# A change to a kernel

A Trainium2 kernel in Tile for eight cores. Each change is traced through the code before it is run; then its result is given, and at the end why.

## The inputs

From the reference program:

~~~python
D_MODEL = 2048
BATCH = 1
SEQ = 512
DEPTH = 1
HEAD_DIM = 64
N_HEADS_A = 16
N_HEADS_B = 16
N_KV_B = 2
REP_B = N_HEADS_B // N_KV_B
D_A = N_HEADS_A * HEAD_DIM
D_B = N_HEADS_B * HEAD_DIM
D_KV_B = N_KV_B * HEAD_DIM
D_MIX = D_A + D_B
IN_COLS = 3 * D_A + D_B + 2 * D_KV_B
N_ALIBI = N_HEADS_A + N_HEADS_B
DILATED_CFG = ((128, 1), (512, 4), (2048, 16))
SWA_WINDOW = 128
BLK = 128
D_FF = -(-(8 * D_MODEL) // (3 * 256)) * 256
EPS = 1e-6
kernel_name = "hybrid_dilated_swa_sink_alibi"
_drawn_inputs = setup_float32
def setup_float32(seed: int = 0) -> dict:
    key = jax.random.key(0)
    ks = jax.random.split(key, 12)
    f32 = jnp.float32
    x = jax.random.normal(ks[0], (BATCH, SEQ, D_MODEL), f32)
    attn_norm = 1.0 + 0.05 * jax.random.normal(ks[1], (DEPTH, D_MODEL), f32)
    w_in = jax.random.normal(ks[2], (DEPTH, D_MODEL, IN_COLS), f32) * D_MODEL ** -0.5
    sinks = 0.5 * jax.random.normal(ks[3], (DEPTH, N_HEADS_B), f32)
    out_norm_a = 1.0 + 0.05 * jax.random.normal(ks[4], (DEPTH, D_A), f32)
    out_norm_b = 1.0 + 0.05 * jax.random.normal(ks[5], (DEPTH, D_B), f32)
    w_out = jax.random.normal(ks[6], (DEPTH, D_MIX, D_MODEL), f32) * D_MIX ** -0.5
    ffn_norm = 1.0 + 0.05 * jax.random.normal(ks[7], (DEPTH, D_MODEL), f32)
    w_gate = jax.random.normal(ks[8], (DEPTH, D_MODEL, D_FF), f32) * D_MODEL ** -0.5
    w_up = jax.random.normal(ks[9], (DEPTH, D_MODEL, D_FF), f32) * D_MODEL ** -0.5
    w_down = jax.random.normal(ks[10], (DEPTH, D_FF, D_MODEL), f32) * D_FF ** -0.5
    final_norm = 1.0 + 0.05 * jax.random.normal(ks[11], (D_MODEL,), f32)
    return {"x": x, "attn_norm": attn_norm, "w_in": w_in, "sinks": sinks,
            "out_norm_a": out_norm_a, "out_norm_b": out_norm_b, "w_out": w_out,
            "ffn_norm": ffn_norm, "w_gate": w_gate, "w_up": w_up, "w_down": w_down,
            "final_norm": final_norm}
def setup_float32(seed=0):
    import zlib
    import numpy as np
    out = dict(_drawn_inputs(seed))
    spreads = {}
    factors = {}
    for name, (base, spread) in spreads.items():
        noise = np.random.default_rng([zlib.crc32(name.encode()), seed]).standard_normal(out[name].shape)
        drawn = base * np.exp(spread * noise) if base else spread * noise
        out[name] = __import__('jax').numpy.asarray(drawn.astype(out[name].dtype))
    for name, factor in factors.items():
        out[name] = (out[name] * factor).astype(out[name].dtype)
    return out
def setup_inputs():
    return {k: jnp.asarray(v).astype(jnp.bfloat16) for k, v in setup_float32(0).items()}
~~~

## The kernel

This version passes the check below. Parts that the changes do not touch are left out, as marked.

~~~python
import contextlib
import numpy as np
from concourse import mybir
import concourse.bass as bass
from concourse.masks import make_identity
ALL = ("core_a", "core_b", "hbm")
BF = mybir.dt.bfloat16
F32 = mybir.dt.float32
ACT = mybir.ActivationFunctionType
ALU = mybir.AluOpType
AX = mybir.AxisListType
ET = mybir.EngineType
EPS = 1e-6
NEG = -1e30
D = 2048
# ... lines 16 to 27 left out
def tables():
# ... lines 29 to 31 left out
    mult = ((dist <= 128).astype(np.float64) + (dist % 4 == 0) + (dist % 16 == 0)) * (dist >= 0)
    lnm = np.where(mult > 0, np.log(np.maximum(mult, 1e-9)), NEG).astype(np.float32)
# ... lines 34 to 37 left out
    return lnm, np.broadcast_to(sl[:, None, :], (8, 128, 4)).astype(np.float32).copy()
def weave(dense, light):
    n, m = len(dense), len(light)
    i = 0
    for j, f in enumerate(light):
        f()
        upto = (j + 1) * n // m
        while i < upto:
            dense[i]()
            i += 1
    while i < n:
        dense[i]()
        i += 1
def kernel(tc, ins, outs):
    nc = tc.nc
    G = [list(range(8))]
    x = ins["x"][0]
    w_in = ins["w_in"][0]
    out = outs[0][0]
    lnm_np, sl_np = tables()
    lnm_d = nc.inline_tensor(lnm_np, name="lnm")
    sl_d = nc.inline_tensor(sl_np, name="slopes")
    def after(later, earlier):
# ... lines 61 to 67 stand in the diff
        attn = attn_cm.__enter__()
        psum = st.enter_context(tc.psum_pool(name="ps", bufs=1))
        early_cm = tc.sbuf_pool(name="early", bufs=1)
        early = early_cm.__enter__()
        nbufs = {"mm": 3, "S": 2, "PT": 2, "po": 1}
        def bank(tag, shape, dt=F32):
            return psum.tile(shape, dt, tag=tag, name=tag, bufs=nbufs[tag])
        GX = pool.tile([128, 8, 1040], BF, name="GX")
        GK = pool.tile([128, 8, 192], BF, name="GK")
# ... lines 77 to 87 stand in the diff
            sem = sems.pop(0)
            inc = cc.remote_dma_broadcast_einops(dst.bitcast(F32), src.bitcast(F32), remote_sem=sem, repeat=pattern,
                                                 sizes=sizes)
# ... lines 91 to 120 stand in the diff
            nc.sync.dma_start(out=wkv[:, 8 * kc:8 * kc + 8, :], in_=wv[:, 8 * kc:8 * kc + 8, 4096:4352])
# ... lines 122 to 137 stand in the diff
                    d = nc.sync.dma_start(out=w[:, 8 * q:8 * q + 8, :],
# ... lines 139 to 144 stand in the diff
        make_identity(nc, idf[:])
        onf = pool.tile([128, 128], F32, name="onf")
        nc.vector.memset(onf[:], 1.0)
        onb = pool.tile([128, 1], BF, name="onb")
        nc.vector.memset(onb[:], 1.0)
        mhalf = pool.tile([128, 4], F32, name="mhalf")
        nc.vector.memset(mhalf[:], -0.5)
        gc = pool.tile([128, 20], F32, name="gc")
        def rstd_from(dst, src, n):
            w = int(np.prod(dst.shape[1:]))
            nc.gpsimd.tensor_scalar(out=dst, in0=src, scalar1=1.0 / n, scalar2=EPS, op0=ALU.mult, op1=ALU.add)
            nc.gpsimd.tensor_tensor(out=dst, in0=dst, in1=mhalf[:, 0:w], op=ALU.pow)
        def bc_rows(dst, rstd, n):
            ps = bank("S", [128, 128 * n])
            for t in range(n):
                dg = rot.tile([128, 128], F32, name="dg")
                nc.vector.tensor_scalar(out=dg[:], in0=idf[:], scalar1=rstd[:, t:t + 1], scalar2=None, op0=ALU.mult)
                nc.tensor.matmul(ps[:, t * 128:(t + 1) * 128], onf[:], dg[:], start=True, stop=True)
            nc.scalar.copy(out=dst, in_=ps[:])
        nc.gpsimd.iota(dist, pattern=[[-1, 512]], base=384, channel_multiplier=1,
                       allow_small_or_imprecise_dtypes=True)
# ... lines 166 to 174 stand in the diff
                                        op0=ALU.mult)
                nc.gpsimd.affine_select(out=mB[h][:], in_=mB[h][:], compare_op=ALU.is_ge, fill=NEG, base=128,
# ... lines 177 to 183 stand in the diff
        qTb, kTb = [attn.tile([128, 512], BF, name=n) for n in ("qTb", "kTb")]
        vB = attn.tile([128, 256], BF, name="vB")
        acc = {}
        def x_tr(kc, hf):
            def f():
                tp = bank("PT", [128, 4, 256], BF)
                for k in range(4):
                    for t in range(2):
                        nc.tensor.transpose(tp[:, k, t * 128:(t + 1) * 128],
                                            xs[:, 2 * hf + t, (4 * kc + k) * 128:(4 * kc + k + 1) * 128], idb[:])
# ... lines 194 to 214 stand in the diff
                    acc["qk"], acc["v"] = bank("mm", [128, 2, 256]), bank("mm", [128, 2, 128])
                qk, v = acc["qk"], acc["v"]
                for k in range(4 * kc, 4 * kc + 4):
                    r = xT[:, k, 256 * hf:256 * hf + 256]
                    nc.tensor.matmul(qk[:, 0, :], wA[0][:, k, :], r, start=k == 0, stop=k == 15, skip_group_check=True)
                    nc.tensor.matmul(qk[:, 1, :], wA[1][:, k, :], r, start=False, stop=k == 15, skip_group_check=True)
                    for t in range(2):
                        nc.tensor.matmul(v[:, t, :], xT[:, k, 256 * hf + t * 128:256 * hf + (t + 1) * 128],
                                         wA[2][:, k, :], start=(k == 0 and t == 0), stop=k == 15,
# ... lines 224 to 230 stand in the diff
                    for t in range(2):
                        nc.scalar.mul(vA[:, 256 * hf + t * 128:256 * hf + (t + 1) * 128], v[:, t, :],
                                      rstd1[:, 2 * hf + t:2 * hf + t + 1])
            return f
        wkk = early.tile([128, 16, 2, 64], BF, name="wkk")
        wvv = early.tile([128, 16, 64], BF, name="wvv")
        xTo = early.tile([128, 16, 128], BF, name="xTo")
        skv = attn.tile([128, 192], BF, name="skv")
        def kv_prep():
            gpid = nc.gpsimd.partition_id()
            grp = gpid // 4
            tl = gpid % 4
            for kc in range(2):
                ks = slice(8 * kc, 8 * kc + 8)
                for dup in range(2):
                    nc.gpsimd.tensor_copy(out=wkk[:, ks, dup, :], in_=wkv[:, ks, bass.ds(grp * 64, 64)])
                nc.gpsimd.tensor_copy(out=wvv[:, ks, :], in_=wkv[:, ks, bass.ds(grp * 64 + 128, 64)])
                nc.gpsimd.tensor_copy(out=xTo[:, ks, :], in_=xT[:, ks, bass.ds(tl * 128, 128)])
        def kv_mm():
            ps = bank("mm", [128, 192])
            for k in range(16):
                nc.tensor.matmul(ps[:, 0:128], wkk[:, k, :, :].rearrange("p a b -> p (a b)"), xTo[:, k, :],
                                 start=k == 0, stop=k == 15, skip_group_check=True)
                nc.tensor.matmul(ps[:, 128:192], xTo[:, k, :], wvv[:, k, :], start=False, stop=k == 15,
                                 skip_group_check=True)
            nc.vector.tensor_copy(out=skv[:], in_=ps[:])
            bcast(GK[:], skv[:], "R p f -> S p R f")
        def kv_take():
            grp = nc.vector.partition_id() // 4
            nc.vector.tensor_tensor(out=kTb[:].rearrange("p (t f) -> p t f", t=4), in0=GK[:, bass.ds(grp * 4, 4), 0:128],
                                    in1=r1bc[:].rearrange("p (t f) -> p t f", t=4), op=ALU.mult)
            nc.vector.tensor_tensor(out=vB[:].rearrange("p (t f) -> p t f", t=4), in0=GK[:, bass.ds(grp * 4, 4), 128:192],
                                    in1=rstd1[:].unsqueeze(2).to_broadcast([128, 4, 64]), op=ALU.mult)
        def q_b(c, hf):
            def f():
                if c == 0:
                    acc["qb"] = bank("mm", [128, 256])
                for k in range(8 * c, 8 * c + 8):
                    nc.tensor.matmul(acc["qb"][:], wA[3][:, k, :], xT[:, k, 256 * hf:256 * hf + 256], start=k == 0,
                                     stop=k == 15)
                if c == 1:
                    hs = slice(256 * hf, 256 * hf + 256)
                    nc.vector.scalar_tensor_tensor(out=qTb[:, hs], in0=acc["qb"][:], scalar=0.125, in1=r1bc[:, hs],
                                                   op0=ALU.mult, op1=ALU.mult)
            return f
        trig = {}
        def attention(is_a, hf):
            q, k, v = (qT, kT, vA) if is_a else (qTb, kTb, vB)
            go, gcol = (0, 16) if is_a else (520, 17)
            st8 = {}
            def s1(t):
                def f():
# ... lines 283 to 312 stand in the diff
                    k0, nb, nk, Ps = st8[t]
                    pt = bank("PT", [128, 2, nk], BF)
                    for h in range(2):
                        for b in range(nb):
                            nc.tensor.transpose(pt[:, h, b * 128:(b + 1) * 128], Ps[h][:, b * 128:(b + 1) * 128], idb[:])
                    pts = attn.tile([128, 2, 512], BF, name="pts", bufs=2)
                    nc.vector.tensor_copy(out=pts[:, 0, 0:nk], in_=pt[:, 0, :])
                    nc.scalar.copy(out=pts[:, 1, 0:nk], in_=pt[:, 1, :])
                    st8[t] = (k0, nb, pts)
                return f
            def s3(t):
                def f():
                    k0, nb, pts = st8[t]
                    if t % 2 == 0:
                        st8["sq"] = attn.tile([128, 256], BF, name="sq", bufs=2)
                        st8["sd"] = attn.tile([128, 2, 130], BF, name="sd", bufs=4)
                    sq, sd = st8["sq"], st8["sd"]
                    po = bank("po", [128, 128])
                    for h in range(2):
                        hp = slice(64 * h, 64 * h + 64)
                        for b in range(nb):
                            kb = k0 + b
                            vv = (v[:, kb * 128 + 64 * h:kb * 128 + 64 * h + 64] if is_a
                                  else v[:, kb * 64:kb * 64 + 64])
                            nc.tensor.matmul(po[hp, :], vv, pts[:, h, b * 128:(b + 1) * 128], start=b == 0,
                                             stop=b == nb - 1)
                    i = t % 2
                    nc.scalar.activation(out=sq[:, 128 * i:128 * i + 128], in_=po[:], func=ACT.Square)
                    nc.vector.tensor_scalar(out=sd[:, i, 0:128], in0=po[:], scalar1=gc[:, gcol:gcol + 1], scalar2=None,
                                            op0=ALU.mult)
                return f
            def s4():
                sq, sd = st8["sq"], st8["sd"]
                pq = bank("S", [128, 2])
                for i in range(2):
                    nc.tensor.matmul(pq[:, i:i + 1], sq[:, 128 * i:128 * i + 128], onb[:], start=True, stop=True)
                nc.scalar.copy(out=sd[:, :, 128:130].bitcast(F32).rearrange("p t o -> p (t o)"), in_=pq[:])
# ... lines 350 to 358 stand in the diff
                def f():
                    if i == 0:
                        st8[t] = bank("mm", [128, 2, 256])
                    for r in range(8):
                        o = 520 * i + 130 * t
# ... lines 364 to 402 stand in the diff
            for t in (2 * hf, 2 * hf + 1):
                nc.vector.reduce_sum(out=rstd2[:, t:t + 1],
                                     in_=G2[:, :, t, 256:258].bitcast(F32).rearrange("p r o -> p (r o)"), axis=AX.X)
            ts = slice(2 * hf, 2 * hf + 2)
            rstd_from(rstd2[:, ts], rstd2[:, ts], D)
            bc_rows(r2bc[:, hf, :], rstd2[:, ts], 2)
        def up(j, hf, lp, wr):
            st8 = {}
            def rhs(k):
                return G2[:, k // 2, 2 * hf:2 * hf + 2, (k % 2) * 128:(k % 2) * 128 + 128]
            def mm(i, k0):
                def f():
                    if i == 0 and k0 == 0:
                        st8["p"] = bank("mm", [128, 2, 256] if j < 5 else [128, 1, 256])
                    w = wr if j == 5 else wgu[("w_gate", "w_up")[i], j // 2]
                    for k in range(k0, k0 + 8):
                        lw = w[:, k, :] if j == 5 else w[:, k, (j % 2) * 128:(j % 2) * 128 + 128]
                        nc.tensor.matmul(st8["p"][:, i, :].rearrange("p (t f) -> p t f", t=2), lw, rhs(k),
                                         start=k == 0, stop=k == 15)
                return f
            def fin():
                p = st8["p"]
                n = 128 if j < 5 else 64
                sl = lp.tile([128, 256], BF, name="sl")
                ac = lp.tile([128, 256], BF, name="ac", bufs=3)
                hs = slice(256 * hf, 256 * hf + 256)
# ... lines 429 to 443 left out
                else:
                    bcast(AR[:, :, hs], ac[0:64], "R (a b) f -> S (R a) b f", {"a": 16, "b": 4})
            ps = [mm(0, 0), mm(0, 8)] + ([mm(1, 0), mm(1, 8)] if j < 5 else [])
            last = ps.pop()
            return ps + [lambda: (last(), fin())]
        s3 = pool.tile([128, 4, 258], BF, name="s3")
        rf = pool.tile([128, 4], F32, name="rf")
        def down(t, lp, wd):
            pd = bank("mm", [128, 256])
            ts = slice(t * 128, (t + 1) * 128)
            for j in range(5):
                for r in range(8):
                    nc.tensor.matmul(pd[:], AC[:, j, r, ts], wd[:, j, r, :], start=(j == 0 and r == 0), stop=False)
            for b in range(4):
                nc.tensor.matmul(pd[:], AR[:, b, ts], wd[:, 5, b, :], start=False, stop=b == 3)
            x2 = lp.tile([128, 256], F32, name="x2")
            nc.vector.tensor_tensor(out=x2[:], in0=pd[:], in1=x1[:, t, :], op=ALU.add)
            junk = rot.tile([128, 1024], BF, name="junk", bufs=2)
            nc.scalar.activation(out=junk[:, 0:256], in_=x2[:], func=ACT.Square, accum_out=s3[:, t, 256:258].bitcast(F32))
            nc.vector.tensor_tensor(out=s3[:, t, 0:256], in0=x2[:], in1=gf[:], op=ALU.mult)
            bcast(GX[:, :, 258 * t:258 * t + 258], s3[:, t, :], "R p f -> S p R f")
        def finish(t, lp):
            nc.vector.reduce_sum(out=rf[:, t:t + 1],
                                 in_=GX[:, :, 258 * t + 256:258 * t + 258].bitcast(F32).rearrange("p r o -> p (r o)"),
                                 axis=AX.X)
            rstd_from(rf[:, t:t + 1], rf[:, t:t + 1], D)
            ot = lp.tile([128, 8, 256], BF, name="ot")
# ... lines 471 to 541 stand in the diff
~~~

## The check

Each version is built for the chip and then run in the instruction-level simulator with its race detector on. The run must end, and the outputs must be finite and agree with the reference within bounds. A version can fail by a data race, a semaphore race, a deadlock, NaN or inf, wrong values, a read of memory that it has not written, or a refusal by the build. The simulator fills memory that was never written with NaN and refuses most reads of bytes that still belong to an earlier tile. Tile gives a tile its slot at its first write; tiles of one tag take their slots in the order in which the code first writes them, while other ready work may be reordered; a deadlock over slots is found when the kernel is built.

## Change 1, to the kernel above

~~~diff
--- before.py
+++ after.py
@@ -61,7 +61,7 @@
         tc.add_manual_dep(later.ins, earlier.ins.name,
                           mybir.DependencyInfo(mybir.DependencyClass.Sync, mybir.DependencyReason.DATA), reason="order")
     with contextlib.ExitStack() as st:
-        st.enter_context(tc.manual_schedule(engines={ET.PE}))
+        st.enter_context(tc.manual_schedule(engines={ET.PE, ET.DVE, ET.Activation, ET.Pool, ET.SP}))
         pool = st.enter_context(tc.sbuf_pool(name="sb", bufs=1))
         rot = st.enter_context(tc.sbuf_pool(name="rot", bufs=3))
         attn_cm = tc.sbuf_pool(name="attn", bufs=1, side="right")
@@ -77,11 +77,14 @@
         G2 = pool.tile([128, 8, 4, 258], BF, name="G2")
         AC = pool.tile([128, 5, 8, 512], BF, name="AC")
         AR = pool.tile([128, 4, 512], BF, name="AR")
-        flat = AC[:].rearrange("p j r f -> p (j r f)")
-        xs = flat[:, 0:8192].rearrange("p (t d) -> p t d", t=4)
-        xT = flat[:, 8192:16384].rearrange("p (k s) -> p k s", k=16)
+        wd = pool.tile([128, 6, 8, 256], BF, name="wd")
+        wdf = wd[:].rearrange("p j r f -> p (j r f)")
+        xs = wdf[:, 0:8192].rearrange("p (t d) -> p t d", t=4)
+        wkv = wdf[:, 8192:12288].rearrange("p (k c) -> p k c", k=16)
+        xT = AC[:].rearrange("p j r f -> p (j r f)")[:, 0:8192].rearrange("p (k s) -> p k s", k=16)
+        g2f = G2[:].rearrange("p r t f -> p (r t f)")
         cc = st.enter_context(
-            tc.collective(replica_groups=G, shared_outs=[t[:] for t in (GX, GK, G2, AC, AR)], sems=23)
+            tc.collective(replica_groups=G, shared_outs=[t[:] for t in (GX, GK, G2, AC, AR)], sems=25)
         )
         sems = list(cc.sems)
         def bcast(dst, src, pattern, sizes=None):
@@ -91,30 +94,37 @@
             trig = cc.last_trigger
             cc.wait_inc(sem, inc, acquire=[dst])
             return trig
-        pid = nc.sync.partition_id()
         xv = x.rearrange("(t p) d -> p t d", p=128)
-        wA = [early.tile([128, 16, 128], BF, name=f"wA{i}") for i in range(4)]
-        wkv = flat[:, 16384:20480].rearrange("p (k c) -> p k c", k=16)
+        wA = [g2f[:, 2048 * i:2048 * i + 2048].rearrange("p (k c) -> p k c", k=16) for i in range(3)]
+        wA.append(early.tile([128, 16, 128], BF, name="wqb")[:])
         wv = w_in.rearrange("(k p) c -> p k c", p=128)
         gains = early.tile([20, 128], BF, name="gains")
         aux = AR[:].rearrange("p b f -> p (b f)").bitcast(F32)
         lnm, dist = aux[:, 0:512], aux[:, 512:1024]
         slc = pool.tile([128, 4], F32, name="slc")
         snk = pool.tile([128, 2], BF, name="snk")
-        for kc in range(4):
+        def ld_x0(kc):
             nc.sync.dma_start(out=xs[:, 0:2, kc * 512:(kc + 1) * 512], in_=xv[:, 0:2, kc * 512:(kc + 1) * 512])
-            if kc == 0:
-                nc.scalar.dma_start(out=gains[0:16, :], in_=ins["attn_norm"][0].rearrange("(k p) -> k p", p=128))
-                nc.scalar.dma_start(out=gains[16:17, :], in_=ins["out_norm_a"][:, :])
-                nc.scalar.dma_start(out=gains[17:18, :], in_=ins["out_norm_b"][:, :])
-                nc.scalar.dma_start(out=gains[18:20, :], in_=ins["ffn_norm"][0].rearrange("(k p) -> k p", p=128))
+        def ld_wa(kc):
             for i in range(3):
                 nc.sync.dma_start(out=wA[i][:, 4 * kc:4 * kc + 4, :],
                                   in_=wv[:, 4 * kc:4 * kc + 4, bass.ds(pid * 128 + 1024 * i, 128)])
-            if kc == 1:
-                nc.sync.dma_start(out=lnm, in_=lnm_d[:, :])
-                nc.sync.dma_start(out=slc[:], in_=sl_d[bass.ds(pid, 1), :, :].rearrange("o p f -> (o p) f"))
-                nc.sync.dma_start(out=snk[:], in_=ins["sinks"][:, :].to_broadcast([128, 2]))
+        ld_x0(0)
+        nc.scalar.dma_start(out=gains[0:16, :], in_=ins["attn_norm"][0].rearrange("(k p) -> k p", p=128))
+        nc.scalar.dma_start(out=gains[16:17, :], in_=ins["out_norm_a"][:, :])
+        nc.scalar.dma_start(out=gains[17:18, :], in_=ins["out_norm_b"][:, :])
+        nc.scalar.dma_start(out=gains[18:20, :], in_=ins["ffn_norm"][0].rearrange("(k p) -> k p", p=128))
+        pid = nc.sync.partition_id()
+        ld_wa(0)
+        ld_x0(1)
+        ld_wa(1)
+        ld_x0(2)
+        ld_x0(3)
+        ld_wa(2)
+        ld_wa(3)
+        nc.sync.dma_start(out=lnm, in_=lnm_d[:, :])
+        nc.sync.dma_start(out=slc[:], in_=sl_d[bass.ds(pid, 1), :, :].rearrange("o p f -> (o p) f"))
+        nc.sync.dma_start(out=snk[:], in_=ins["sinks"][:, :].to_broadcast([128, 2]))
         for kc in range(2):
             nc.sync.dma_start(out=xs[:, 2:4, kc * 1024:(kc + 1) * 1024], in_=xv[:, 2:4, kc * 1024:(kc + 1) * 1024])
         for kc in range(2):
@@ -122,16 +132,19 @@
         for kc in range(2):
             nc.sync.dma_start(out=wA[3][:, 8 * kc:8 * kc + 8, :],
                               in_=wv[:, 8 * kc:8 * kc + 8, bass.ds(pid * 128 + 3072, 128)])
+        wo = pool.tile([128, 16, 256], BF, name="wo")
         xo = pool.tile([128, 4, 256], BF, name="xo")
-        nc.sync.dma_start(out=xo[:], in_=xv[:, :, bass.ds(pid * 256, 256)])
-        wo = pool.tile([128, 16, 256], BF, name="wo")
-        nc.sync.dma_start(out=wo[:], in_=ins["w_out"][0].rearrange("(k p) c -> p k c", p=128))
         gf = pool.tile([128, 256], BF, name="gf")
-        nc.sync.dma_start(out=gf[:], in_=ins["final_norm"][:].rearrange("(o c) -> o c", o=1).to_broadcast([128, 256]))
+        def ld_wo():
+            for q in range(2):
+                nc.sync.dma_start(out=wo[:, 8 * q:8 * q + 8, :],
+                                  in_=ins["w_out"][0].rearrange("(k p) c -> p k c", p=128)[:, 8 * q:8 * q + 8, :])
+            nc.sync.dma_start(out=xo[:], in_=xv[:, :, bass.ds(pid * 256, 256)])
+            nc.sync.dma_start(out=gf[:], in_=ins["final_norm"][:].rearrange("(o c) -> o c", o=1).to_broadcast([128, 256]))
         wgu = {}
-        def load_up_block(b, p, gate=None):
+        def load_up_block(b, p, gate, names=("w_gate", "w_up")):
             lo, hi = 256 * b, min(704, 256 * b + 256)
-            for n in ("w_gate", "w_up"):
+            for n in names:
                 w = p.tile([128, 16, hi - lo], BF, name=f"{n}{b}", bufs=1)
                 wgu[n, b] = w
                 for q in range(2):
@@ -139,6 +152,8 @@
                                           in_=ins[n][0].rearrange("(k p) c -> p k c", p=128)[:, 8 * q:8 * q + 8, lo:hi])
                     if gate is not None:
                         after(d, gate)
+        warm = pool.tile([128, 512], BF, name="warm")
+        nc.vector.memset(warm[:], 0.5)
         idb = pool.tile([128, 128], BF, name="idb")
         make_identity(nc, idb[:])
         idf = pool.tile([128, 128], F32, name="idf")
@@ -166,9 +181,14 @@
         mA = [attn.tile([128, 512], F32, name=f"mA{h}") for h in range(2)]
         mB = [attn.tile([128, 256], F32, name=f"mB{h}") for h in range(2)]
         nsk = pool.tile([128, 2], F32, name="nsk")
+        LB0 = [attn.tile([128, 129], F32, name=f"LBz{h}") for h in range(2)]
+        LB = [[attn.tile([128, 257], F32, name=f"LB{h}{i}") for i in range(2)] for h in range(2)]
         def biases():
             nc.vector.tensor_scalar(out=nsk[:], in0=snk[:], scalar1=-1.0, scalar2=None, op0=ALU.mult)
             for h in range(2):
+                nc.vector.tensor_copy(out=LB0[h][:, 128:129], in_=nsk[:, h:h + 1])
+                for i in range(2):
+                    nc.vector.tensor_copy(out=LB[h][i][:, 256:257], in_=nsk[:, h:h + 1])
                 nc.vector.scalar_tensor_tensor(out=mA[h][:], in0=dist, scalar=slc[:, h:h + 1], in1=lnm,
                                                op0=ALU.mult, op1=ALU.add)
                 nc.gpsimd.tensor_scalar(out=mB[h][:], in0=dist[:, 256:512], scalar1=slc[:, 2 + h:3 + h], scalar2=None,
@@ -177,7 +197,7 @@
                                         pattern=[[-1, 256]], channel_multiplier=1)
                 nc.gpsimd.affine_select(out=mB[h][:], in_=mB[h][:], compare_op=ALU.is_ge, fill=NEG, base=-1,
                                         pattern=[[1, 256]], channel_multiplier=-1)
-        ssq = pool.tile([128, 4, 2], F32, name="ssq")
+        ssq = pool.tile([128, 4, 4], F32, name="ssq")
         rstd1 = pool.tile([128, 4], F32, name="rstd1")
         r1bc = attn.tile([128, 512], F32, name="r1bc")
         qT, kT, vA = [attn.tile([128, 512], BF, name=n) for n in ("qTa", "kTa", "vA")]
@@ -194,21 +214,24 @@
                 for k in range(4):
                     kk = 4 * kc + k
                     o = xT[:, kk, 256 * hf:256 * hf + 256]
-                    if k % 2 == 0 or hf == 1:
+                    if k < 2 or (hf == 1 and k == 2):
                         nc.vector.tensor_scalar(out=o, in0=tp[:, k, :], scalar1=gc[:, kk:kk + 1], scalar2=None,
                                                 op0=ALU.mult)
                     else:
                         nc.scalar.mul(o, tp[:, k, :], gc[:, kk:kk + 1])
-                if kc % 2 == 1:
-                    for t in range(2):
-                        junk = rot.tile([128, 1024], BF, name="junk", bufs=2)
-                        nc.scalar.activation(out=junk[:], in_=xs[:, 2 * hf + t, (kc - 1) * 512:(kc + 1) * 512],
-                                             func=ACT.Square, accum_out=ssq[:, 2 * hf + t, kc // 2:kc // 2 + 1])
-                if kc == 3:
-                    ts = slice(2 * hf, 2 * hf + 2)
-                    nc.vector.reduce_sum(out=rstd1[:, ts], in_=ssq[:, ts, :], axis=AX.X)
-                    rstd_from(rstd1[:, ts], rstd1[:, ts], D)
             return f
+        def x_sq(hf, kc, n):
+            for t in range(2):
+                junk = rot.tile([128, 1024], BF, name="junk", bufs=2)
+                nc.scalar.activation(out=junk[:, 0:512 * n], in_=xs[:, 2 * hf + t, kc * 512:(kc + n) * 512],
+                                     func=ACT.Square, accum_out=ssq[:, 2 * hf + t, kc:kc + 1])
+        def x_rstd(hf):
+            ts = slice(2 * hf, 2 * hf + 2)
+            if hf == 0:
+                nc.vector.reduce_sum(out=rstd1[:, ts], in_=ssq[:, ts, :], axis=AX.X)
+            else:
+                nc.vector.reduce_sum(out=rstd1[:, ts], in_=ssq[:, ts, 0:3:2], axis=AX.X)
+            rstd_from(rstd1[:, ts], rstd1[:, ts], D)
         def qkv_a(kc, hf):
             def f():
                 if kc == 0:
@@ -224,7 +247,6 @@
                                          skip_group_check=True)
                 if kc == 3:
                     hs = slice(256 * hf, 256 * hf + 256)
-                    bc_rows(r1bc[:, hs], rstd1[:, 2 * hf:2 * hf + 2], 2)
                     nc.vector.scalar_tensor_tensor(out=qT[:, hs], in0=qk[:, 0, :], scalar=0.125, in1=r1bc[:, hs],
                                                    op0=ALU.mult, op1=ALU.mult)
                     nc.vector.tensor_tensor(out=kT[:, hs], in0=qk[:, 1, :], in1=r1bc[:, hs], op=ALU.mult)
@@ -283,30 +305,42 @@
                     k0 = 0 if is_a else max(0, t - 1)
                     nb = t + 1 - k0
                     nk = nb * 128
-                    st8[t] = (k0, nb, nk, [])
+                    nm = rot.tile([128, 2], F32, name="nm", bufs=4)
+                    ss = rot.tile([128, 2], F32, name="ss", bufs=4)
+                    sps, Ls, Ps = [], [], []
                     for h in range(2):
                         hp = slice(64 * h, 64 * h + 64)
                         sp = bank("S", [128, 512])
                         nc.tensor.matmul(sp[:, 0:nk], q[hp, t * 128:(t + 1) * 128], k[hp, k0 * 128:k0 * 128 + nk],
                                          start=True, stop=True)
-                        L = attn.tile([128, 513], F32, name="L", bufs=4)
-                        nm = rot.tile([128, 1], F32, name="nm", bufs=8)
-                        ss = rot.tile([128, 1], F32, name="ss", bufs=8)
+                        sps.append(sp)
+                    for h in range(2):
                         if is_a:
+                            L = attn.tile([128, 512], F32, name="L", bufs=4)
                             bias, init, ne = mA[h][:, 512 - nk:512], 3e38, nk
                         else:
+                            L = LB0[h] if t == 0 else LB[h][t % 2]
                             bias, init, ne = mB[h][:, 256 - nk:256], nsk[:, h:h + 1], nk + 1
-                            nc.gpsimd.tensor_copy(out=L[:, nk:nk + 1], in_=nsk[:, h:h + 1])
-                        nc.vector.tensor_tensor_reduce(out=L[:, 0:nk], in0=sp[:, 0:nk], in1=bias, scale=-1.0,
-                                                       scalar=init, op0=ALU.add, op1=ALU.min, accum_out=nm[:])
+                        nc.vector.tensor_tensor_reduce(out=L[:, 0:nk], in0=sps[h][:, 0:nk], in1=bias, scale=-1.0,
+                                                       scalar=init, op0=ALU.add, op1=ALU.min,
+                                                       accum_out=nm[:, h:h + 1])
                         P = attn.tile([128, 513], BF, name="P", bufs=4)
-                        nc.scalar.activation(out=P[:, 0:ne], in_=L[:, 0:ne], func=ACT.Exp, bias=nm[:], scale=-1.0,
-                                             accum_out=ss[:])
-                        nc.vector.reciprocal(out=ss[:], in_=ss[:])
+                        nc.scalar.activation(out=P[:, 0:ne], in_=L[:, 0:ne], func=ACT.Exp, bias=nm[:, h:h + 1],
+                                             scale=-1.0, accum_out=ss[:, h:h + 1])
+                        Ps.append(P)
+                    st8[t] = (k0, nb, nk, Ps, ss)
+                return f
+            def s1b(t):
+                def f():
+                    k0, nb, nk, Ps, ss = st8[t]
+                    nc.vector.reciprocal(out=ss[:], in_=ss[:])
+                    Pns = []
+                    for h in range(2):
                         Pn = attn.tile([128, 512], BF, name="Pn", bufs=4)
-                        nc.vector.tensor_scalar(out=Pn[:, 0:nk], in0=P[:, 0:nk], scalar1=ss[:], scalar2=None,
-                                                op0=ALU.mult)
-                        st8[t][3].append(Pn)
+                        nc.vector.tensor_scalar(out=Pn[:, 0:nk], in0=Ps[h][:, 0:nk], scalar1=ss[:, h:h + 1],
+                                                scalar2=None, op0=ALU.mult)
+                        Pns.append(Pn)
+                    st8[t] = (k0, nb, nk, Pns)
                 return f
             def s2(t):
                 def f():
@@ -350,9 +384,9 @@
                 gw = GX[:, :, go + 260 * hf:go + 260 * hf + 260]
                 trig[is_a, hf] = bcast(gw, sd[:].rearrange("p t f -> p (t f)"), "R p f -> S p R f")
             a, b = 2 * hf, 2 * hf + 1
-            return [s1(a), s1(b), s2(a), s3(a), s2(b), s3(b), s4]
+            return [s1(a), s1b(a), s1(b), s2(a), s1b(b), s3(a), s2(b), s3(b), s4]
         x1 = pool.tile([128, 4, 256], F32, name="x1")
-        rab = pool.tile([128, 4, 2], F32, name="rab")
+        rab = pool.tile([128, 2, 4], F32, name="rab")
         def w_out(hf):
             st8 = {}
             def part(t, i):
@@ -364,39 +398,43 @@
                         nc.tensor.matmul(st8[t][:, i, :], GX[:, r, o:o + 128], wo[:, 8 * i + r, :], start=r == 0,
                                          stop=r == 7)
                 return f
+            def stats(i):
+                def f():
+                    for t in (2 * hf, 2 * hf + 1):
+                        o = 520 * i + 130 * t + 128
+                        nc.vector.reduce_sum(out=rab[:, i, t:t + 1],
+                                             in_=GX[:, :, o:o + 2].bitcast(F32).rearrange("p r o -> p (r o)"), axis=AX.X)
+                    ts = slice(2 * hf, 2 * hf + 2)
+                    rstd_from(rab[:, i, ts], rab[:, i, ts], 1024)
+                return f
+            def fin_a(t):
+                def f():
+                    nc.vector.scalar_tensor_tensor(out=x1[:, t, :], in0=st8[t][:, 0, :], scalar=rab[:, 0, t:t + 1],
+                                                   in1=xo[:, t, :], op0=ALU.mult, op1=ALU.add)
+                return f
             def fin(t):
                 def f():
-                    for i in range(2):
-                        o = 520 * i + 130 * t + 128
-                        nc.vector.reduce_sum(out=rab[:, t, i:i + 1],
-                                             in_=GX[:, :, o:o + 2].bitcast(F32).rearrange("p r o -> p (r o)"), axis=AX.X)
-                    rstd_from(rab[:, t, :], rab[:, t, :], 1024)
-                    if t % 2 == 0:
-                        st8["s2"] = rot.tile([128, 2, 258], BF, name="s2", bufs=2)
-                    s2 = st8["s2"]
+                    s2 = rot.tile([128, 258], BF, name="s2", bufs=2)
                     pw = st8[t]
-                    nc.vector.scalar_tensor_tensor(out=x1[:, t, :], in0=pw[:, 0, :], scalar=rab[:, t, 0:1],
-                                                   in1=xo[:, t, :], op0=ALU.mult, op1=ALU.add)
                     x1b = rot.tile([128, 256], BF, name="x1b", bufs=2)
-                    nc.vector.scalar_tensor_tensor(out=x1b[:], in0=pw[:, 1, :], scalar=rab[:, t, 1:2], in1=x1[:, t, :],
-                                                   op0=ALU.mult, op1=ALU.add)
-                    nc.vector.scalar_tensor_tensor(out=x1[:, t, :], in0=pw[:, 1, :], scalar=rab[:, t, 1:2],
+                    nc.vector.scalar_tensor_tensor(out=x1b[:], in0=pw[:, 1, :], scalar=rab[:, 1, t:t + 1],
                                                    in1=x1[:, t, :], op0=ALU.mult, op1=ALU.add)
                     junk = rot.tile([128, 1024], BF, name="junk", bufs=2)
-                    nc.scalar.activation(out=junk[:, 0:256], in_=x1[:, t, :], func=ACT.Square,
-                                         accum_out=s2[:, t % 2, 256:258].bitcast(F32))
+                    nc.scalar.activation(out=junk[:, 0:256], in_=x1b[:], func=ACT.Square,
+                                         accum_out=s2[:, 256:258].bitcast(F32))
                     tp = bank("PT", [128, 256], BF)
                     for c in range(2):
                         nc.tensor.transpose(tp[:, c * 128:(c + 1) * 128], x1b[:, c * 128:(c + 1) * 128], idb[:])
-                    nc.vector.tensor_scalar(out=s2[:, t % 2, 0:128], in0=tp[:, 0:128], scalar1=gc[:, 18:19],
+                    nc.vector.tensor_scalar(out=s2[:, 0:128], in0=tp[:, 0:128], scalar1=gc[:, 18:19],
                                             scalar2=None, op0=ALU.mult)
-                    nc.scalar.mul(s2[:, t % 2, 128:256], tp[:, 128:256], gc[:, 19:20])
-                    if t % 2 == 1:
-                        gw = G2[:, :, t - 1:t + 1, :].rearrange("p r t f -> p r (t f)")
-                        trig["x1", hf] = bcast(gw, s2[:].rearrange("p t f -> p (t f)"), "R p f -> S p R f")
+                    nc.scalar.mul(s2[:, 128:256], tp[:, 128:256], gc[:, 19:20])
+                    trig["x1", t] = bcast(G2[:, :, t, :], s2[:], "R p f -> S p R f")
+                    nc.vector.scalar_tensor_tensor(out=x1[:, t, :], in0=pw[:, 1, :], scalar=rab[:, 1, t:t + 1],
+                                                   in1=x1[:, t, :], op0=ALU.mult, op1=ALU.add)
                 return f
             a, b = 2 * hf, 2 * hf + 1
-            return [part(a, 0), part(b, 0)], [part(a, 1), part(b, 1), fin(a), fin(b)]
+            return {"A": [part(a, 0), part(b, 0)], "SA": stats(0), "FA": [fin_a(a), fin_a(b)], "SB": stats(1),
+                    "B": [part(a, 1), part(b, 1)], "F": [fin(a), fin(b)]}
         rstd2 = pool.tile([128, 4], F32, name="rstd2")
         r2bc = pool.tile([128, 2, 256], F32, name="r2bc")
         def up_stats(hf):
@@ -471,71 +509,151 @@
             nc.vector.tensor_scalar(out=ot[:], in0=GX[:, :, 258 * t:258 * t + 256], scalar1=rf[:, t:t + 1],
                                     scalar2=None, op0=ALU.mult)
             nc.sync.dma_start(out=out[t * 128:(t + 1) * 128, :], in_=ot[:].rearrange("p r c -> p (r c)"))
+        def dummy(n):
+            def f():
+                ps = bank("po", [128, 512])
+                for _ in range(n):
+                    nc.tensor.matmul(ps[:], warm[:, 0:128], warm[:], start=True, stop=True)
+            return f
+        dummy(6)()
         gps = bank("S", [128, 20], BF)
         nc.tensor.transpose(gps[:], gains[:], idb[0:20, 0:20])
         nc.vector.tensor_copy(out=gc[:], in_=gps[:])
         x_tr(0, 0)()
-        for kc in range(4):
-            if kc < 3:
-                x_tr(kc + 1, 0)()
-            qkv_a(kc, 0)()
-            if kc == 1:
-                biases()
-        dense = [x_tr(0, 1), x_tr(1, 1), qkv_a(0, 1), x_tr(2, 1), qkv_a(1, 1), x_tr(3, 1), qkv_a(2, 1), qkv_a(3, 1)]
-        weave(dense, attention(True, 0))
+        x_sq(0, 0, 1)
+        dummy(4)()
+        x_tr(1, 0)()
+        qkv_a(0, 0)()
+        x_sq(0, 1, 1)
+        dummy(4)()
+        x_tr(2, 0)()
+        qkv_a(1, 0)()
+        x_sq(0, 2, 1)
+        dummy(4)()
+        x_tr(3, 0)()
+        x_sq(0, 3, 1)
+        x_rstd(0)
+        bc_rows(r1bc[:, 0:256], rstd1[:, 0:2], 2)
+        qkv_a(2, 0)()
+        dummy(4)()
+        qkv_a(3, 0)()
+        biases()
+        A0 = attention(True, 0)
+        A0[0]()
+        x_sq(1, 0, 2)
+        x_tr(0, 1)()
+        A0[1]()
+        x_tr(1, 1)()
+        A0[2]()
+        qkv_a(0, 1)()
+        x_sq(1, 2, 2)
+        x_rstd(1)
+        A0[3]()
+        x_tr(2, 1)()
+        A0[4]()
+        qkv_a(1, 1)()
+        A0[5]()
+        A0[6]()
+        x_tr(3, 1)()
+        bc_rows(r1bc[:, 256:512], rstd1[:, 2:4], 2)
+        A0[7]()
+        qkv_a(2, 1)()
+        A0[8]()
+        load_up_block(0, pool, trig[True, 0], ("w_gate",))
         kv_prep()
+        qkv_a(3, 1)()
+        kv_mm()
+        ld_wo()
+        A1 = attention(True, 1)
+        A1[0]()
         q_b(0, 0)()
-        kv_mm()
+        A1[1]()
         q_b(1, 0)()
-        load_up_block(0, pool, trig[True, 0])
-        aA1 = attention(True, 1)
-        aB0 = attention(False, 0)
+        A1[2]()
+        q_b(0, 1)()
+        A1[3]()
+        q_b(1, 1)()
+        A1[4]()
         kv_take()
-        weave([q_b(0, 1), q_b(1, 1)], aA1[0:3] + aB0[0:2])
+        B0 = attention(False, 0)
+        A1[5]()
+        B0[0]()
+        A1[6]()
+        B0[1]()
+        B0[2]()
+        A1[7]()
+        B0[3]()
+        B0[4]()
+        A1[8]()
+        B0[5]()
+        load_up_block(0, pool, trig[True, 1], ("w_up",))
         early_cm.__exit__(None, None, None)
         late = st.enter_context(tc.sbuf_pool(name="late", bufs=1, reuse_waits="tile"))
-        for f in (aA1[3], aB0[2], aA1[4], aB0[3], aA1[5], aB0[4], aA1[6], aB0[5], aB0[6]):
-            f()
-        aB1 = attention(False, 1)
-        wa0, wb0 = w_out(0)
-        weave(wa0, aB1[0:3])
-        load_up_block(1, pool, trig[False, 0])
-        weave(wb0[0:2], aB1[3:7])
-        wb0[2]()
-        wb0[3]()
+        w0, w1 = w_out(0), w_out(1)
+        w0["SA"]()
+        B0[6]()
+        w0["A"][0]()
+        B0[7]()
+        w0["A"][1]()
+        B0[8]()
+        load_up_block(1, late, trig[False, 0])
+        B1 = attention(False, 1)
+        w0["FA"][0]()
+        w0["FA"][1]()
+        B1[0]()
+        w1["SA"]()
+        w1["A"][0]()
+        B1[1]()
+        B1[2]()
+        w1["A"][1]()
+        B1[3]()
+        B1[4]()
+        B1[5]()
+        w0["SB"]()
+        w0["B"][0]()
+        w0["F"][0]()
+        w0["B"][1]()
+        w0["F"][1]()
+        B1[6]()
+        B1[7]()
+        B1[8]()
         attn_cm.__exit__(None, None, None)
         lp = st.enter_context(tc.sbuf_pool(name="lp", bufs=2, side="right", reuse_waits="tile"))
-        load_up_block(2, lp, trig["x1", 0])
+        load_up_block(2, lp, trig["x1", 1])
         wr = lp.tile([128, 16, 128], BF, name="wr", bufs=1)
+        w1["FA"][0]()
+        w1["FA"][1]()
+        dummy(8)()
+        up_stats(0)
+        for f in up(0, 0, lp, wr):
+            f()
+        w1["SB"]()
+        for f in w1["B"]:
+            f()
+        u1 = up(1, 0, lp, wr)
+        w1["F"][0]()
+        u1[0]()
+        w1["F"][1]()
+        for f in u1[1:]:
+            f()
         nc.gpsimd.tensor_copy(out=wr[:, :, 0:64], in_=wgu["w_gate", 2][:, :, 128:192])
         nc.gpsimd.tensor_copy(out=wr[:, :, 64:128], in_=wgu["w_up", 2][:, :, 128:192])
-        wa1, wb1 = w_out(1)
-        for f in wa1:
-            f()
-        up_stats(0)
-        for f in up(0, 0, lp, wr) + wb1[0:2] + up(1, 0, lp, wr)[0:0]:
-            f()
-        u1 = up(1, 0, lp, wr)
-        u1[0]()
-        wb1[2]()
-        wb1[3]()
-        for f in u1[1:]:
-            f()
-        wd = late.tile([128, 6, 8, 256], BF, name="wd")
         wdv = ins["w_down"][0].rearrange("(r f) c -> r f c", r=8)
+        for r in range(8):
+            d = nc.sync.dma_start(out=wd[:, 0:5, r, :], in_=wdv[r, 0:640, :].rearrange("(j p) c -> p j c", p=128))
+            after(d, trig["x1", 3])
+        for r in range(8):
+            d = nc.sync.dma_start(out=wd[16 * r:16 * r + 16, 5, 0:4, :],
+                                  in_=wdv[r, 640:704, :].rearrange("(a b) c -> a b c", b=4))
         for j in range(2, 6):
             for f in up(j, 0, lp, wr):
                 f()
-        for r in range(8):
-            d = nc.sync.dma_start(out=wd[:, 0:5, r, :], in_=wdv[r, 0:640, :].rearrange("(j p) c -> p j c", p=128))
-            after(d, trig["x1", 1])
-        for r in range(8):
-            d = nc.sync.dma_start(out=wd[16 * r:16 * r + 16, 5, 0:4, :],
-                                  in_=wdv[r, 640:704, :].rearrange("(a b) c -> a b c", b=4))
         up_stats(1)
         for j in range(6):
             for f in up(j, 1, lp, wr):
                 f()
         for t in range(4):
             down(t, lp, wd)
-            finish(t, lp)
+            if t > 0:
+                finish(t - 1, lp)
+        finish(3, lp)
~~~

### Trace

1. Hunks in diff order.
   - `manual_schedule` grows from PE to PE, DVE, Activation, Pool and SP.
   - `wd` becomes a `pool` tile. `xs` and `wkv` alias it, `xT` moves to AC columns 0..8191, `wA[0..2]` alias G2, and `sems` goes from 23 to 25.
   - The loads are reordered, and `wo` is split into two DMAs.
   - `warm`, `LB0` and `LB` are added. `ssq` becomes [128,4,4].
   - `x_tr` loses its squares and rstd to `x_sq` and `x_rstd`. `qkv_a` loses its `bc_rows`.
   - `attention` gains `s1b`. `nm` and `ss` become [128,2] with 4 buffers.
   - `w_out` returns a dict of A, SA, FA, SB, B and F. `rab` is [128,2,4], and x1 is broadcast once per t.
   - The driver is rewritten with `dummy` and a new interleaving of `mm`, `S`, `PT` and `po` tiles.

2. Aliases. `wd` holds 6*8*256 = 12288 elements. `xs` takes 0..8191 and `wkv` takes 8192..12287, an exact fit. G2 holds 8*4*258 = 8256 elements, and three `wA` views take 6144. `xT` takes 8192 of AC's 20480. All are in bounds.

3. Could a peer write G2 while this core still reads `wA`?
   - The last read is `qkv_a(3,1)`.
   - A peer sends x1 for t=0 only in `w0["F"][0]`, whose matmuls read `GX[:, r, o:o + 128]` for every r, including this core's B0 part.
   - This core sends that part in `B0[8]`. Its PE work comes after `qkv_a(3,1)`, and the Trainium skill states that matmuls start and complete in program order. The chain closes it.
   - The same chain, one broadcast later, covers `xT` in AC: its readers `q_b(1,1)` and `kv_prep` precede this core's B0 and x1 broadcasts.

4. Semaphores: GK 1, attention 4, x1 4 (one per t), up 6*2 = 12, down 4, which makes 25. This agrees with `sems=25`; the old form had two x1 broadcasts and 23.

5. Is every read column of `ssq` written? For hf=0, kc = 0,1,2,3 with n=1 fills columns 0..3, and all four are summed. For hf=1, `x_sq(1, 0, 2)` fills column 0 and `x_sq(1, 2, 2)` fills column 2; `0:3:2` reads columns 0 and 2. Closed.

6. Sink column. For t=0, nk=128 and ne=129, so `LB0[h]` column 128 is read; `biases()` writes it. For t=1..3, nk=256 and column 256 of `LB[h][t % 2]` is read, which is also written there. The scaling is unchanged. `r1bc[:, 0:256]` is written before `qkv_a(3, 0)` and `r1bc[:, 256:512]` before `qkv_a(3, 1)`. Closed.

7. Trigger keys. Each attention list has nine entries, with `s4` at index 8. `A0[8]`, `A1[8]` and `B0[8]` each precede the load gated on their trigger. `trig["x1", 1]` is set in `w0["F"][1]`, before `load_up_block(2, ...)`. Closed.

8. SBUF at its fullest, in bytes with 32-byte padding.
   - `pool`: GX 16640, GK 3072, G2 16512, AC 40960, AR 4096, wd 24576, wo 8192, xo 2048, gf 512, warm 1024, idb, idf and onf 1280, x1 4096, r2bc 2048, s3 2080, block 0 weights 16384, small tiles 448. Total 143968.
   - `rot`: 8000. `attn`: 43328.
   - `early`: 14592, giving 209888. With `late` (two tiles of 8192) in its place, the total is 211680.
   - The Trainium skill gives about 208 KiB usable, 212992 bytes. The printed tiles fit, with about 1,200 to spare. Left-out lines could hold others, and nothing printed shows that.

9. PSUM banks: `nbufs = {"mm": 3, "S": 2, "PT": 2, "po": 1}` is eight banks and lies outside every hunk. The `dummy` tile [128,512] F32 is exactly one bank. `s1` takes two `S` tiles and consumes both before returning. `bc_rows` and `s4` take one and release it within the call. `PT` users also finish in or right after their call.

10. The `mm` tag during projections. `qkv_a(0, hf)` takes two tiles, held until `qkv_a(3, hf)`. `kv_mm` takes one after that, and the `q_b` tiles live one at a time. At most three are live. Closed for this part.

11. The `mm` tag in `w_out`: do four t tiles live at once? `part` allocates with `if i == 0: st8[t] = bank("mm", [128, 2, 256])`. The tile is used again by `part(t, 1)`, which writes `st8[t][:, i, :]`, and by `fin`, which reads `pw[:, 1, :]`. Its release must therefore follow F for that t. Driver order:
   - `w0["A"][0]()`: t=0, first slot.
   - `w0["A"][1]()`: t=1, second slot.
   - `w0["FA"][0]()` and `w0["FA"][1]()` read column 0 only and release nothing.
   - `w1["A"][0]()`: t=2, third slot.
   - `w1["A"][1]()`: t=3, a fourth tile of a three-slot tag.
   - Only afterwards come `w0["SB"]()`, `w0["B"][0]()`, `w0["F"][0]()`, and the same for t=1.

12. Could any slot be free at `w1["A"][1]`? The t=0 tile still needs the matmuls of `w0["B"][0]`, the t=1 tile those of `w0["B"][1]`, and the t=2 tile `w1["B"]`, later still. All are PE instructions. PE is in `manual_schedule`, so its order is the code's order. The first matmul of t=3 waits for a slot whose release needs a PE matmul queued behind it. That is a cycle, independent of timing.

13. Could the two `w_out` calls share a tile? `st8 = {}` is made afresh in each call, and keys 0,1 and 2,3 differ anyway. B1's steps between use `S`, `PT` and `po`, not `mm`. The cycle stands.

14. The rest of the driver. After `w0["F"]`, tiles t=2 and t=3 plus one `up(0, 0)` tile make three; `u1[0]` comes after `w1["F"][0]`. That stretch would fit. `down` writes GX for t while `finish(t - 1)` reads a disjoint 258-column range.

15. Ranking. The certain fault is the fourth live `mm` tile at `w1["A"][1]`. It waits on `w0["B"][0]` behind it on the same in-order engine, and on the reads in `w0["F"][0]`, which wait for `w0["B"][0]`. Slot deadlocks are found while the kernel is built, before any data flows. The narrow SBUF margin is the only competing concern, and the printed sum fits. The forecast is a deadlock over the `mm` slots.

Verdict before the run: it deadlocks (chance of passing: 3 in 100).

### Result

The version deadlocked.

~~~text
concourse.bass_interp.DeadlockException: Deadlock detected!
Tile mm_951 (needed by I-952, InstMatmult from kernel.py::398) is waiting for a slot of tag 'mm' (without tag= or offset=, a tile's tag is its name) of pool 'ps' (bufs=3); all of that tag's slots are held by mm_870, mm_886, mm_925.
If the tiles on a line above must be live at the same time, raise bufs= for their tag or give some of them another tag.
Core 0, ins I-953, InstMatmult from kernel.py::398 deadlocked waiting for instruction I-952, InstMatmult from kernel.py::398 to start in instruction I-953
Core 0, ins I-954, InstMatmult from kernel.py::398 deadlocked waiting for instruction I-953, InstMatmult from kernel.py::398 to start in instruction I-954
Core 0, ins I-961, InstMatmult from kernel.py::351 deadlocked waiting for instruction I-959, InstMatmult from kernel.py::398 to start in instruction I-961
Core 0, ins I-962, InstMatmult from kernel.py::351 deadlocked waiting for instruction I-961, InstMatmult from kernel.py::351 to start in instruction I-962
Core 0, ins I-963, InstMatmult from kernel.py::351 deadlocked waiting for instruction I-961, InstMatmult from kernels/tile_own_a
~~~

## Trying a fix

Steps 11 and 12 found it. The message's mm_951, needed by matmul I-952 (line 398), is the t=3 tile of `w1["A"][1]()`; mm_870, mm_886 and mm_925 are the t=0, t=1 and t=2 tiles that hold the three slots. The message is cut at its end.

~~~diff
--- before.py
+++ after.py
@@ -606,5 +606,4 @@
         B1[1]()
         B1[2]()
-        w1["A"][1]()
         B1[3]()
         B1[4]()
@@ -615,4 +614,5 @@
         w0["B"][1]()
         w0["F"][1]()
+        w1["A"][1]()
         B1[6]()
         B1[7]()
~~~

At the moved call the tiles of t=0 and t=1 have their last matmuls and reads ahead of it, so t=3 finds a slot. Then t=2, t=3 and the `up(0, 0)` tile make three, and `w1["F"][0]` precedes `u1[0]`. No tile or PSUM bank is added. The risk left is a second fault in the new aliases of `wd`, G2 and AC that the build stop hid. Chance of passing: 85 in 100.

The patched version passed the check.

The run confirms that moving `w1["A"][1]()` clears the slot cycle, and no second fault showed; the patched version was not run on a chip. The patch cures the fault. The t=3 first-half matmuls now come after `B1[3]` to `B1[5]` and after both fins of `w_out(0)`; the rest of the new interleaving stays. By the same count the call could stand two calls earlier, right after `w0["F"][0]()`, where every use of the t=0 tile is already written; that placement was not run.

## Why change 1 failed

The rule is that a slot is free only after its tile's last use, and PE under `manual_schedule` keeps the written order, so an allocation must not stand ahead of the PE work that frees its slot. `w0["FA"]` frees nothing, since `fin` still reads half 1. The starting kernel ran both fins of `w_out(0)` before `wa1`, so at most two such tiles were live at once.

On a chip. The build stops while the instructions are being ordered, so no program exists and nothing reaches a chip.

The trace in hindsight. Steps 11 and 12 decided it, and they hold.

Step 3 is false in one phrase: `w0["F"][0]`, "whose matmuls read `GX[:, r, o:o + 128]` for every r". `fin` issues two transposes of `x1b` on PE; the GX matmuls are in `part`, so in `w0["B"][0]`. Its chain survives, since `fin` reads that result.

Recounted and right: 25 semaphores (1+4+4+12+4), nine entries per attention list, 211680 bytes with about 1,200 spare, eight banks. Step 8 named left-out lines as its space doubt. The patched version passed the check, and its patch neither adds nor removes a tile, so the run settles that doubt.

To carry over. When two calls of a split stage are interleaved on an engine kept in written order, list each tile of a tag from first write to last use, and check that no allocation needs a slot whose release waits for work written later on that engine, even when the last use is on another engine.
